# A change to a kernel

A Trainium2 kernel in raw Bass. Each change is traced through the code before it is run; then its result is given, and at the end why.

## The inputs

From the reference program:

~~~python
D_MODEL = 1024
BATCH = 1
SEQ = 256
DEPTH = 1
CHUNK = 64
N_HEADS_A = 16
HEAD_A = D_MODEL // N_HEADS_A
WIDTH_A = N_HEADS_A * HEAD_A
D_DECAY_LORA = 64
D_AAA_LORA = 64
D_GATE_LORA = 160
GN_EPS = 64e-5
SPLITS_A = (WIDTH_A, WIDTH_A, WIDTH_A, D_DECAY_LORA, D_AAA_LORA, D_GATE_LORA)
COLS_A = sum(SPLITS_A)
GMLP_CHUNK = 2 * CHUNK
N_GROUPS_B = 8
GROUP_B = 128
WIDTH_B = N_GROUPS_B * GROUP_B
LN_EPS = 1e-5
N_BRANCHES = 2
IN_COLS = COLS_A + 2 * WIDTH_B + N_BRANCHES * D_MODEL
N_EXPERTS = 32
TOP_K = 4
D_FF_EXPERT = D_MODEL
SWIGLU_LIMIT = 7.0
SWIGLU_ALPHA = 1.702
MOE_BLOCK = 128
RMS_EPS = 1e-5
kernel_name = "hybrid_rwkv7_gmlp_gated_moe_block"
_drawn_inputs = setup_inputs
def setup_inputs(seed: int = 0) -> dict:
    key = jax.random.key(seed)
    ks = jax.random.split(key, 32)
    L, D = DEPTH, D_MODEL
    f32 = jnp.float32
    def nrm(k, shape, scale):
        return jax.random.normal(k, shape, f32) * scale
    return {
        "x": jax.random.normal(ks[0], (BATCH, SEQ, D), f32),
        "norm1_g": 1.0 + nrm(ks[1], (L, D), 0.05),
        "w_in": nrm(ks[2], (L, D, IN_COLS), D ** -0.5),
        "b_gate": nrm(ks[3], (L, N_BRANCHES * D), 0.1),
        "time_mix": jax.random.uniform(ks[4], (L, COLS_A), f32),
        "w_decay_up": nrm(ks[5], (L, D_DECAY_LORA, WIDTH_A), D_DECAY_LORA ** -0.5),
        "w0": jax.random.uniform(ks[6], (L, WIDTH_A), f32, minval=-5.0, maxval=-1.0),
        "a_up": nrm(ks[7], (L, D_AAA_LORA, WIDTH_A), D_AAA_LORA ** -0.5),
        "a0": nrm(ks[8], (L, WIDTH_A), 0.1),
        "g_up": nrm(ks[9], (L, D_GATE_LORA, WIDTH_A), D_GATE_LORA ** -0.5),
        "k_k": 0.85 + nrm(ks[10], (L, WIDTH_A), 0.05),
        "k_a": 1.0 + nrm(ks[11], (L, WIDTH_A), 0.05),
        "r_k": nrm(ks[12], (L, WIDTH_A), 0.1),
        "gn_w": 1.0 + nrm(ks[13], (L, WIDTH_A), 0.05),
        "gn_b": nrm(ks[14], (L, WIDTH_A), 0.02),
        "ln_v_g": 1.0 + nrm(ks[15], (L, WIDTH_B), 0.05),
        "ln_v_b": nrm(ks[16], (L, WIDTH_B), 0.02),
        "w_spatial": nrm(ks[17], (L, N_GROUPS_B, GMLP_CHUNK, GMLP_CHUNK), GMLP_CHUNK ** -0.5),
        "b_spatial": 1.0 + nrm(ks[18], (L, N_GROUPS_B, GMLP_CHUNK), 0.1),
        "w_out": nrm(ks[19], (L, D, D), D ** -0.5),
        "norm2_g": 1.0 + nrm(ks[20], (L, D), 0.05),
        "w_router": nrm(ks[21], (L, D, N_EXPERTS), D ** -0.5),
        "b_router": nrm(ks[22], (L, N_EXPERTS), 0.01),
        "w_gate_up": nrm(ks[23], (L, N_EXPERTS, D, 2 * D_FF_EXPERT), D ** -0.5),
        "b_gate_up": nrm(ks[24], (L, N_EXPERTS, 2 * D_FF_EXPERT), 0.02),
        "w_down": nrm(ks[25], (L, N_EXPERTS, D_FF_EXPERT, D), D_FF_EXPERT ** -0.5),
        "b_down": nrm(ks[26], (L, N_EXPERTS, D), 0.02),
        "norm_f_g": 1.0 + nrm(ks[27], (D,), 0.05),
    }
def setup_inputs(seed=0):
    import zlib
    import numpy as np
    out = dict(_drawn_inputs(seed))
    spreads = {}
    factors = {'a0': 2.706, 'gn_b': 3.046, 'ln_v_b': 4.28, 'b_gate_up': 5.598, 'b_down': 6.461}
    for name, (base, spread) in spreads.items():
        noise = np.random.default_rng([zlib.crc32(name.encode()), seed]).standard_normal(out[name].shape)
        drawn = base * np.exp(spread * noise) if base else spread * noise
        out[name] = __import__('jax').numpy.asarray(drawn.astype(out[name].dtype))
    for name, factor in factors.items():
        out[name] = (out[name] * factor).astype(out[name].dtype)
    return out
~~~

## The kernel

This version passes the check below. Parts that the changes do not touch are left out, as marked.

~~~python
import numpy as np
import concourse.bass as bass
from concourse import mybir
from contextlib import ExitStack
T, D = 256, 1024
P = 128
KT = D // P
TB = T // P
HEADS, HD = 16, 64
CH = 64
NCH = T // CH
PAIRS = HEADS * NCH
LORA = 64
GLORA = 160
COLS_A = 3 * D + 2 * LORA + GLORA
GROUPS = 8
EXPERTS, TOPK = 32, 4
FF = D
# ... lines 19 to 53 left out
def build(nc, cst, x, norm1_g, w_in, b_gate, time_mix, w_decay_up, w0, a_up, a0, g_up, k_k, k_a, r_k,
# ... lines 55 to 57 left out
    ALU, ACT, AX = mybir.AluOpType, mybir.ActivationFunctionType, mybir.AxisListType
    V, S, G, E = nc.vector, nc.scalar, nc.gpsimd, nc.tensor
    MUL, ADD, SUB = ALU.mult, ALU.add, ALU.subtract
    ctx = ExitStack()
    with ctx:
        KB = 1024
# ... lines 64 to 68 left out
        class Map:
            def __init__(self, lo, hi):
                self.at, self.hi = lo, hi
            def take(self, name, cols, dt=fp32, parts=P):
                t = at(name, self.at, cols, dt, parts)
                self.at += -(-4 * cols // 32) * 32
                assert self.at <= self.hi, (name, self.at, self.hi)
                return t
        END = TOP - BASE
# ... lines 78 to 80 left out
        xacc = keep.take("xacc", TB * D)
        small = keep.take("small", 512)
        WBUF = keep.at
        wa = at("wa", WBUF, 8 * KT * P)
        wb = at("wb", WBUF, 2 * KT * 512)
        bc = at("bc", WBUF + 32 * KB, 4 * D)
        RING, PIECE = 6, 2 * FF
        ring = at("ring", WBUF, RING * PIECE)
        FRONT = WBUF + 48 * KB
# ... lines 90 to 93 left out
        bk = m.take("bk", PAIRS * HD)
        vtok = m.take("vtok", TB * D)
        sg = m.take("sg", 2 * T)
        bonus = m.take("bonus", TB * HEADS)
# ... lines 98 to 112 left out
        m2 = Map(m.at, END)
        vsb = m2.take("vsb", TB * D)
        mb = m2.take("mb", TB * D)
        LATE = m2.at
        al = m2.take("al", 1024)
        xl = m2.take("xl", 1024)
        prod = m2.take("prod", 1024)
        x1w = m2.take("x1w", PAIRS * 32, parts=CH)
        wsr = m2.take("wsr", GROUPS * P)
        wst = m2.take("wst", GROUPS * P)
        m3 = Map(LATE, END)
# ... lines 124 to 134 stand in the diff
        h2 = m4.take("h2", TB * D)
        lg, el, mask = (m4.take(n, TB * EXPERTS) for n in ("lg", "el", "mask"))
        mx = m4.take("mx", TB * 8)
        ix = m4.take("ix", TB * 8, u32)
# ... lines 139 to 147 stand in the diff
        h2h = m5.take("h2h", TB * D, f32r)
        h2l = m5.take("h2l", TB * D, f32r)
        posm = m5.take("posm", TB * EXPERTS)
        gate = m5.take("gate", TB * EXPERTS)
        npass = m5.take("npass", 8, i32)
        gs = m5.take("gs", 8)
        nf = m5.take("nf", D)
        m5 = Map(FRONT, FRONT + SPLIT)
# ... lines 156 to 175 left out
        def C(name, rows=slice(0, P)):
            a, n = CST[name]
            return cs_[rows, a:a + n]
# ... lines 179 to 182 left out
        scr_b = nc.dram_tensor("scr_b", [EXPERTS, 2, 2 * FF], f32r).ap()
        ps = ctx.enter_context(nc.psum_tensor("ps", [P, 8 * 512], fp32))
        def bank(b, lo=0, n=512, parts=slice(0, P)):
            return ps[parts, 512 * b + lo:512 * b + lo + n]
        def sem(name):
            return ctx.enter_context(nc.semaphore(name))
        stage_end = [sem(f"stage_end{i + 1}") for i in range(5)]
        misc = [sem(f"misc_loaded{i}") for i in range(2)]
        x_in = sem("x_in")
        wa_full = [sem(f"wa_full{i}") for i in range(8)]
        wb_full = [sem(f"wb_full{i}") for i in range(2)]
# ... lines 194 to 201 stand in the diff
                 "ug_ready up_done up_sig uv_v v_put vec_ps vec_ready vn_ready w1_done w1_out ws_in wst_copied wst_ps "
                 "wst_ready x1_ready x21_done x21_out x_st zeroed xe_ready xn_ready xrms xt_done xt_hi "
                 "xt_in xt_lo y_done y_hi y_lo y_out yc_ready yc_sq yvar z_copied zk_ready zr_ready zs_used").split()
        sm = {n: sem(n) for n in names}
        bias_in = sem("bias_in")
        ring_full = [sem(f"ring_full{i}") for i in range(RING)]
        ring_read = [sem(f"ring_read{i}") for i in range(RING)]
        class Chain:
            def __init__(self, eng, s):
                self.eng, self.s, self.n = eng, s, 0
            def __call__(self, ins):
                self.n += 1
                ins.then_inc(self.s, 1)
# ... lines 215 to 221 left out
        def meet(eng, k):
            eng.drain().then_inc(stage_end[k - 1], 1)
            eng.wait_ge(stage_end[k - 1], 4 if k < 4 else 5)
        block = ctx.enter_context(nc.Block())
        a_cols = [(3 * D, P), (3 * D + P, P), (3 * D + 2 * P, 32)]
        for c in range(KT):
            a_cols += [(D + c * P, P), (c * P, P), (2 * D + c * P, P)]
        NA = len(a_cols)
# ... lines 230 to 236 stand in the diff
        GU_SPLITS = KT - 1
        def passes(eng):
            return eng.value_load(npass[0:1, 0:1], min_val=1, max_val=T // SLOTS)
        def eno(p, e):
            return p * EXPERTS + e
        def ring_at(p, e, s):
            edge = isinstance(e, int)
            o = s if edge and e == 0 else s - 12 if edge and e == EXPERTS else s - 4
            return o % RING, p * (PER_PASS // RING) + 2 * e + (o // RING + 1)
        def split_no(p, e, s):
            before = sum(1 for i in range(s) if i not in UNSPLIT)
# ... lines 248 to 282 left out
        def _(sp):
            w_in_v = w_in[0].rearrange("(k p) n -> p k n", p=P)
            wa_v = wa[:, :].rearrange("p (s k n) -> p s k n", s=8, k=KT)
            wb_v = wb[:, :].rearrange("p (s k n) -> p s k n", s=2, k=KT)
# ... lines 287 to 295 left out
            for n in range(NBC + 2):
                if n >= 2:
                    sp.wait_ge(sm["pb_done"], 2 * (n - 1))
                src = w_in_v[:, :, b_cols[n]:b_cols[n] + 512] if n < NBC else w_out_v[:, :, 512 * (n - NBC):512 * (n - NBC + 1)]
# ... lines 300 to 321 left out
            for tb in range(TB):
                sp.dma_start(out[0, tb * P:(tb + 1) * P, :], xacc[:, tb * D:(tb + 1) * D]).then_inc(sm["stored"], 16)
            sp.wait_ge(sm["stored"], 32)
        @block.gpsimd
        def _(pool):
            nc.gpsimd.memset(vrow[0:VROWS, :], 0.0).then_inc(sm["zeroed"], 1)
            pool.wait_ge(sm["zeroed"], 1)
            def rows(name, src, n):
                r = VEC[name][0]
                pool.dma_start(vrow[r:r + n, :], src.rearrange("(r p) -> r p", p=P)).then_inc(misc[1], 16)
# ... lines 332 to 346 left out
            for half in range(2):
                h = slice(32 * half, 32 * half + 32)
                pool.dma_start(scr_a[half * PAIRS:(half + 1) * PAIRS].rearrange("l s t -> s l t"),
                               gup_v[h, :, h]).then_inc(sm["lanes_st"], 16)
            pool.wait_ge(sm["lanes_st"], 32)
            pool.dma_start(al[:, :], scr_a.rearrange("l s t -> l (s t)")).then_inc(sm["lanes_ld"], 16)
            pool.dma_start(wsr[:, :].rearrange("i (g j) -> i g j", g=GROUPS),
                           w_spatial[0].rearrange("g i j -> i g j")).then_inc(sm["ws_in"], 16)
            for i, src in enumerate((ln_v_g[0], ln_v_b[0], b_gate[0, 0:D], b_gate[0, D:2 * D])):
                pool.dma_start(bc[:, i * D:(i + 1) * D], src.partition_broadcast(P)).then_inc(sm["bc_in"], 16)
            pool.wait_ge(sm["lanes_done"], 1)
            pool.dma_start(scr_x.rearrange("l s t -> l (s t)"), xl[:, :]).then_inc(sm["x_st"], 16)
            pool.wait_ge(sm["x_st"], 16)
            for half in range(2):
                h = slice(32 * half, 32 * half + 32)
                pool.dma_start(gup_v[h, :, h], scr_x[half * PAIRS:(half + 1) * PAIRS].rearrange("l s t -> s l t")).then_inc(sm["xt_in"], 16)
# ... lines 363 to 371 stand in the diff
            pool.dma_start(bd[:, :], b_down[0]).then_inc(sm["late_in"], 16)
            pool.dma_start(bg[:, :], b_gate_up[0]).then_inc(sm["late_in"], 16)
            pool.wait_ge(sm["b_split"], 1)
            pool.dma_start(scr_b[:, 0, :], bgh[:, :]).then_inc(sm["b_st"], 16)
            pool.dma_start(scr_b[:, 1, :], bgl[:, :]).then_inc(sm["b_st"], 16)
            pool.wait_ge(sm["b_st"], 32)
            meet(pool, 4)
# ... lines 379 to 382 left out
            def bias(p, e):
# ... lines 384 to 390 left out
        def _(act):
# ... lines 392 to 394 left out
            for tb in range(TB):
                if tb:
                    act.wait_ge(sm["sumsq"], tb)
                act_(xj[:, :], xacc[:, tb * D:(tb + 1) * D], ACT.Square, accum_out=small[:, tb:tb + 1]).then_inc(sm["sumsq"], 1)
                own("sumsq")
            act.wait_ge(sm["sumsq"], 2)
            act.wait_ge(misc[0], 16)
            act.wait_ge(sm["eps_ready"], 1)
            act_(small[:, 2:4], small[:, 0:2], ACT.Sqrt, scale=1.0 / D, bias=small[:, 60:61]).then_inc(sm["xrms"], 1)
            own("xrms")
            n_z = [0]
            def zcopy(dst, rows=P):
                n = n_z[0]
                act.wait_ge(sm["proj_done"], n + 1)
                act_(dst[0:rows, 1:T + 1], bank(n % 2, 0, T, slice(0, rows)), ACT.Copy).then_inc(sm["z_copied"], 1)
# ... lines 410 to 415 left out
            act_(zs[0][0][0:LORA, :], zs[0][0][0:LORA, :], ACT.Tanh).then_inc(sm["lo_act"], 1)
# ... lines 417 to 419 left out
            act_(sg[0:32, T:2 * T], zs[0][2][0:32, :], ACT.Sigmoid).then_inc(sm["lo_act"], 1)
# ... lines 421 to 444 left out
            for c in range(KT):
# ... lines 446 to 454 left out
                act_(nrm[:, :], bank(2, 0, T), ACT.Sqrt).then_inc(sm["nrm_ready"], 1)
# ... lines 456 to 461 left out
                act_(inv[:, :], csum[:, :], ACT.Exp, scale=KAPPA).then_inc(sm["dec_ready"], 1)
# ... lines 463 to 467 left out
            act_(wst[:, :], ps[:, 4 * 512:6 * 512], ACT.Copy).then_inc(sm["wst_copied"], 1)
            own("wst_copied")
            for n in range(4):
                for tb in range(TB):
                    m_ = 2 * n + tb
                    act.wait_ge(sm["pb_done"], m_ + 1)
                    dst = (vsb if n < 2 else mb)[:, tb * D + 512 * (n % 2):tb * D + 512 * (n % 2) + 512]
                    act_(dst, bank(m_ % 4), ACT.Gelu).then_inc(sm["pb_out"], 1)
                    own("pb_out")
            for tb in range(TB):
                act.wait_ge(sm["ln_mean"], tb + 1)
                act_(al[:, :], vsb[:, tb * D:(tb + 1) * D], ACT.Square, accum_out=small[:, 10 + tb:11 + tb]).then_inc(sm["ln_sq"], 1)
                own("ln_sq")
                act.wait_ge(sm["ln_sq"], tb + 1)
            act_(small[:, 12:14], small[:, 10:12], ACT.Sqrt, scale=1.0 / D, bias=small[:, 61:62]).then_inc(sm["ln_sqrt"], 1)
            own("ln_sqrt")
            for n in range(4, 8):
                for tb in range(TB):
                    m_ = 2 * (n - 4) + tb
                    act.wait_ge(sm["gate_pre"], m_ + 1)
# ... lines 488 to 491 left out
                    else:
                        ga = vsb[:, tb * D + 512 * (n % 2):tb * D + 512 * (n % 2) + 512]
                        act_(ga, ga, ACT.Sigmoid).then_inc(sm["gate_sig"], 1)
                        own("gate_sig")
            for r in range(4):
                act.wait_ge(sm["w1_done"], r + 1)
                act_(x1w[32:64, r * 512:(r + 1) * 512], bank(4, 0, 512, slice(32, 64)), ACT.Copy).then_inc(sm["w1_out"], 1)
                own("w1_out")
            meet(act, 2)
            vt_odd = vtok[:, :].rearrange("p (b n) -> p b n", b=TB)
            for c in range(NCH):
# ... lines 503 to 557 stand in the diff
            tiles = lambda a: a.rearrange("p (k s) -> p k s", k=KT)
            def hi(p, e, s, u):
                if s in UNSPLIT:
                    return
                slot, fill = ring_at(p, e, s)
# ... lines 563 to 565 left out
                act_(wh[buf][:, :], ring[:, slot * PIECE:(slot + 1) * PIECE], ACT.Copy).then_inc(sm["hi_ready"], 1)
            def task(p, e, what, u):
                if what == "y":
                    act.wait_ge(sm["split_used"], last_down(p, e - 2) + NB)
                    act_(yh[:, :], ps[:, 4 * 512:6 * 512], ACT.Copy, scale=gs[:, (u - 2) % 4:(u - 2) % 4 + 1]).then_inc(sm["y_hi"], 1)
                if what == "at":
# ... lines 572 to 574 left out
                    act_(halves(as_)[:, :, 0, :], tiles(bank(6)), ACT.Copy).then_inc(sm["at_hi"], 1)
                if what == "ga":
                    act.wait_ge(sm["ga_done"], eno(p, e) + 2)
                    act_(xe[:, :], ps[0:SLOTS, 6 * 512:8 * 512], ACT.Copy).then_inc(sm["xe_ready"], 1)
                if what == "xt":
# ... lines 580 to 584 left out
                    act_(halves(xs[b])[:, :, 0, :], tiles(bank(6)), ACT.Copy).then_inc(sm["xt_hi"], 1)
                if what == "low":
                    act.wait_ge(sm["split_used"], last_gu(p, e) + NB)
                    act_(comb[SLOTS:P, :], ps[SLOTS:P, 0:4 * 512], ACT.Copy).then_inc(sm["cb_ready"], 1)
                if what == "glu":
                    act.wait_ge(sm["gc_ready"], eno(p, e) + 1)
                    act_(sgm[:, :], gc[:, :], ACT.Sigmoid, scale=ALPHA).then_inc(sm["sig_done"], 1)
            moe_steps(act, hi, task, PLAN_ACT)
            meet(act, 5)
            for tb in range(TB):
                act_(ring[:, 0:D], xacc[:, tb * D:(tb + 1) * D], ACT.Square, accum_out=small[:, 20 + tb:21 + tb]).then_inc(sm["sumsq"], 1)
                own("sumsq")
            act_(small[:, 22:24], small[:, 20:22], ACT.Sqrt, scale=1.0 / D, bias=small[:, 60:61]).then_inc(sm["xrms"], 1)
        @block.vector
        def _(dve):
# ... lines 600 to 602 left out
            V.memset(small[:, 62:63], GN_EPS).then_inc(sm["eps_ready"], 1)
# ... lines 604 to 624 left out
            def mix(src, dst, col, count, rows=P, done=None):
# ... lines 626 to 628 left out
                ins = V.scalar_tensor_tensor(dst[r, :], tmp[r, :], col[r, :], src[r, 1:T + 1], MUL, ADD)
# ... lines 630 to 689 left out
            dve.sem_inc(sm["lanes_done"], 1)
            dve.wait_ge(sm["wst_copied"], 1)
            V.tensor_tensor(wst[:, :].rearrange("p (g i) -> p g i", g=GROUPS), wst[:, :].rearrange("p (g i) -> p g i", g=GROUPS),
                            C("causal").unsqueeze(1).to_broadcast([P, GROUPS, P]), MUL).then_inc(sm["wst_ready"], 1)
            own("wst_ready")
            dve.wait_ge(sm["bc_in"], 64)
            dve.wait_ge(sm["pb_out"], 4)
            for tb in range(TB):
                v_ = vsb[:, tb * D:(tb + 1) * D]
                link(V.tensor_reduce(small[:, 14 + tb:15 + tb], v_, AX.X, ADD))
                link(V.tensor_scalar(small[:, 16 + tb:17 + tb], small[:, 14 + tb:15 + tb], 1.0 / D, None, MUL))
                V.tensor_scalar(v_, v_, small[:, 16 + tb:17 + tb], None, SUB).then_inc(sm["ln_mean"], 1)
                own("ln_mean")
            dve.wait_ge(sm["ln_sqrt"], 1)
            link(V.reciprocal(small[:, 18:20], small[:, 12:14]))
            for tb in range(TB):
                v_ = vsb[:, tb * D:(tb + 1) * D]
                link(V.scalar_tensor_tensor(v_, v_, small[:, 18 + tb:19 + tb], bc[:, 0:D], MUL, MUL))
                V.tensor_tensor(v_, v_, bc[:, D:2 * D], ADD).then_inc(sm["vn_ready"], 1)
# ... lines 709 to 718 left out
            for n in range(4, 8):
                for tb in range(TB):
                    m_ = 2 * n + tb
                    dve.wait_ge(sm["pb_done"], m_ + 1)
                    dst = (prod[:, (m_ % 2) * 512:(m_ % 2) * 512 + 512] if n < 6
                           else vsb[:, tb * D + 512 * (n % 2):tb * D + 512 * (n % 2) + 512])
                    bias = bc[:, (3 if n < 6 else 2) * D + 512 * (n % 2):(3 if n < 6 else 2) * D + 512 * (n % 2) + 512]
                    V.tensor_tensor(dst, bank(m_ % 4), bias, ADD).then_inc(sm["gate_pre"], 1)
                    own("gate_pre")
                    if n < 6:
                        dve.wait_ge(sm["gate_sig"], m_ - 8 + 1)
# ... lines 730 to 735 left out
            for r in range(4):
                dve.wait_ge(sm["x21_done"], r + 1)
                V.tensor_copy(gup_q[0:32, 16 * r:16 * r + 16, 32:64],
                              bank(5, 0, 512, slice(0, 32)).rearrange("s (q t) -> s q t", q=16)).then_inc(sm["x21_out"], 1)
                own("x21_out")
            meet(dve, 2)
# ... lines 742 to 747 stand in the diff
                    if c:
                        dve.wait_ge(sm["y_done"], 2 * c)
                    V.tensor_copy(uv[0:CH, g * 512:(g + 1) * 512], bank(2 + g, 0, 512, slice(0, CH))).then_inc(sm["u_out"], 1)
                    own("u_out")
                if c == NCH - 1:
                    break
                for g in range(2):
# ... lines 755 to 817 stand in the diff
                link(V.max_index(i8, m8, lg[:, e_]))
# ... lines 819 to 833 stand in the diff
            link(V.reduce_max(small[:, 40:41], bank(1, 128, EXPERTS), AX.X))
            link(V.tensor_scalar(small[:, 41:42], small[:, 40:41], SLOTS + 0.5, 1.0, ALU.is_gt, ADD))
            for k in range(2, T // SLOTS):
                link(V.scalar_tensor_tensor(small[:, 41:42], small[:, 40:41], k * SLOTS + 0.5, small[:, 41:42], ALU.is_gt, ADD))
            link(V.tensor_copy(npass[:, 0:1], small[:, 41:42]))
            dve.wait_ge(sm["gt_ps"], 1)
            V.tensor_copy(gt[:, :], bank(7, 0, T, slice(0, EXPERTS))).then_inc(sm["gt_ready"], 1)
            own("gt_ready")
            dve.wait_ge(sm["bd_done"], 1)
            V.tensor_tensor(xacc[:, :], xacc[:, :], ps[:, 2 * 512:6 * 512], ADD).then_inc(sm["sc_added"], 1)
# ... lines 844 to 849 left out
            def lo(p, e, s, u):
# ... lines 851 to 854 left out
                dve.wait_ge(sm["hi_ready"], split_no(p, e, s) + 1)
                V.tensor_tensor(wl[buf][:, :], ring[:, slot * PIECE:(slot + 1) * PIECE], wh[buf][:, :].bitcast(fp32), SUB).then_inc(ring_read[slot], 1)
            def task(p, e, what, u):
# ... lines 858 to 867 left out
                if what == "y":
                    dve.wait_ge(sm["y_hi"], n - 1)
                    V.scalar_tensor_tensor(yl[:, :], ps[:, 4 * 512:6 * 512], gs[:, (u - 2) % 4:(u - 2) % 4 + 1],
                                           yh[:, :].bitcast(fp32), MUL, SUB).then_inc(sm["y_lo"], 1)
                if what in ("sc0", "sc1"):
# ... lines 873 to 876 left out
                    V.tensor_tensor(o, o, ps[:, 6 * 512:8 * 512], ADD).then_inc(sm["sc_added"], 1)
                if what == "at":
                    dve.wait_ge(sm["at_hi"], n)
                    V.tensor_tensor(halves(as_)[:, :, 1, :], tiles(bank(6)), halves(as_)[:, :, 0, :].bitcast(fp32), SUB).then_inc(sm["at_lo"], 1)
                if what == "xt":
                    dve.wait_ge(sm["xt_hi"], n + 2)
                    b = (u + 1) % 2
                    V.tensor_tensor(halves(xs[b])[:, :, 1, :], tiles(bank(6)), halves(xs[b])[:, :, 0, :].bitcast(fp32), SUB).then_inc(sm["xt_lo"], 1)
                if what == "glu":
# ... lines 886 to 888 left out
                    V.tensor_scalar(uc[:, :], pairs[:, 1, :], LIMIT, -LIMIT, ALU.min, ALU.max).then_inc(sm["gu_read"], 1)
                if what == "act":
                    dve.wait_ge(sm["gu_read"], n + 1)
                    V.scalar_tensor_tensor(uc[:, :], uc[:, :], 1.0, gc[:, :], ADD, MUL).then_inc(sm["ug_ready"], 1)
                    dve.wait_ge(sm["ug_ready"], n)
                    dve.wait_ge(sm["sig_done"], n)
                    V.tensor_tensor(acts[:, :], uc[:, :], sgm[:, :], MUL).then_inc(sm["act_ready"], 1)
                if what == "next":
                    V.tensor_scalar(posm[:, :], posm[:, :], float(-SLOTS), None, ADD).then_inc(sm["pos_moved"], 1)
            dve.sem_inc(sm["pos_moved"], 1)
            dve.sem_inc(sm["gu_read"], 1)
# ... lines 900 to 906 stand in the diff
                V.scalar_tensor_tensor(o, o, small[:, 24 + tb:25 + tb], nf[:, :], MUL, MUL).then_inc(sm["fin_ready"], 1)
        @block.tensor
        def _(pe):
            mm, tr = E.matmul, E.transpose
            ident = C("ident")
# ... lines 912 to 914 left out
            tr(bank(4, 0, VROWS), vrow[0:VROWS, :], ident[0:VROWS, 0:VROWS]).then_inc(sm["vec_ps"], 1)
            for tb in range(TB):
# ... lines 917 to 919 left out
                last.then_inc(sm["h_ps"], 1)
            wa_v = wa[:, :].rearrange("p (s k n) -> p s k n", s=8, k=KT)
            pe.wait_ge(sm["h_ready"], 2)
# ... lines 923 to 932 left out
            pe.wait_ge(sm["lo_act"], 1)
# ... lines 934 to 940 left out
            pe.wait_ge(sm["lo_act"], 2)
            def products(c):
                b = c % 2
                pe.wait_ge(sm["feat_ready"], c + 1)
                if c:
                    pe.wait_ge(sm["gram_out"], c)
# ... lines 947 to 950 left out
                last.then_inc(sm["gram_done"], 1)
# ... lines 952 to 974 left out
            wb_v = wb[:, :].rearrange("p (s k n) -> p s k n", s=2, k=KT)
            def chunk(n, lhs, free, b0=None):
                pe.wait_ge(wb_full[n % 2], 16 * (n // 2 + 1))
                for tb in range(TB):
                    m_ = 2 * n + tb
                    free(m_)
                    for k in range(KT):
                        last = mm(bank(m_ % 4), lhs[:, k, tb * P:(tb + 1) * P], wb_v[:, n % 2, k, :], start=k == 0, stop=k == KT - 1)
                    last.then_inc(sm["pb_done"], 1)
            def out_free(m_):
                if m_ >= 12:
                    pe.wait_ge(sm["gate_pre"], m_ - 12 + 1)
                elif m_ >= 4:
                    pe.wait_ge(sm["pb_out"], m_ - 4 + 1)
# ... lines 989 to 1005 left out
            for r in range(4):
                if r:
                    pe.wait_ge(sm["x21_out"], r)
                for q in range(16):
                    pr = 16 * r + q
                    last = mm(bank(4, 32 * q, 32, slice(32, 64)), gup_q[0:32, pr, 32:64], x1w[0:32, pr * 32:(pr + 1) * 32], start=True, stop=True)
                last.then_inc(sm["w1_done"], 1)
                pe.wait_ge(sm["w1_out"], r + 1)
                for q in range(16):
                    pr = 16 * r + q
# ... lines 1016 to 1024 stand in the diff
                        pe.wait_ge(sm["r_out"], 2 * (c - 1) + g + 1)
                    for i in range(8):
                        h = 8 * g + i
                        q = h * NCH + c
                        last = mm(bank(g, i * HD, HD, slice(0, CH)), arg[:, q * P:q * P + CH], zst[:, c * D + h * HD:c * D + (h + 1) * HD], start=True, stop=True)
# ... lines 1030 to 1037 stand in the diff
                        last = mm(bank(2 + g, i * HD, HD, slice(0, CH)), gup[:, q * P:q * P + CH], rhs[:, h * HD:(h + 1) * HD], start=True, stop=True)
                    last.then_inc(sm["u_done"], 1)
                pe.wait_ge(sm["uv_v"], c + 1)
                for g in range(2):
# ... lines 1042 to 1053 stand in the diff
                for g in range(2):
                    for i in range(8):
                        h = 8 * g + i
                        q = h * NCH + c
                        o = bank(6 + g, i * HD, HD, slice(y0, y0 + CH))
# ... lines 1059 to 1097 stand in the diff
            mm(bank(1, EXPERTS, EXPERTS), C("before"), m1_, start=True, stop=False)
            mm(bank(1, EXPERTS, EXPERTS), C("ones"), m0, start=False, stop=True)
            mm(bank(1, 128, EXPERTS), C("ones"), m0, start=True, stop=False)
            mm(bank(1, 128, EXPERTS), C("ones"), m1_, start=False, stop=True).then_inc(sm["pos_done"], 1)
            pe.wait_ge(sm["gate_ready"], 2)
            for tb in range(TB):
                last = tr(bank(7, tb * P, P, slice(0, EXPERTS)), gate[:, tb * EXPERTS:(tb + 1) * EXPERTS], ident)
            last.then_inc(sm["gt_ps"], 1)
            pe.wait_ge(sm["gt_ready"], 1)
# ... lines 1107 to 1116 left out
            pe.wait_ge(sm["mrg_ready"], 1)
# ... lines 1118 to 1123 left out
            def step(p, e, s, u):
                slot, fill = ring_at(p, e, s)
                buf = split_buf(e, s, u)
                if s == 0:
                    ne = eno(p, e)
                    pe.wait_ge(sm["gu_read"], ne + 1)
# ... lines 1130 to 1227 left out
~~~

## The check

Each version is built for the chip and then run in the instruction-level simulator with its race detector on. The run must end, and the outputs must be finite and agree with the reference within bounds. A version can fail by a data race, a semaphore race, a deadlock, NaN or inf, wrong values, a read of memory that it has not written, or a refusal by the build. The simulator fills memory that was never written with NaN and refuses most reads of bytes that still belong to an earlier tile.

## Change 1, to the kernel above

~~~diff
--- before.py
+++ after.py
@@ -124,11 +124,15 @@
         zst = m3.take("zst", NCH * HEADS * HD)
         uv = m3.take("uv", HEADS * HD)
         rhs = m3.take("rhs", HEADS * HD, parts=CH)
+        gu1 = m3.take("gu1", D)
+        gu2 = bc[0:32, 3 * D:4 * D]
+        yt = zst[:, 0:D]
         ysb = at("ysb", FRONT, TB * D)
-        m4 = Map(FRONT + 8 * KB, FRONT + 88 * KB)
-        gu1 = m4.take("gu1", D)
-        gu2 = m4.take("gu2", D, parts=32)
-        yt = m4.take("yt", D)
+        m4 = Map(FRONT + 8 * KB, FRONT + 64 * KB)
+        bg = m4.take("bg", 2 * FF, parts=EXPERTS)
+        bgh = m4.take("bgh", 2 * FF, f32r, parts=EXPERTS)
+        bgl = m4.take("bgl", 2 * FF, f32r, parts=EXPERTS)
+        m4 = Map(FRONT + 64 * KB, FRONT + 88 * KB)
         mT = m4.take("mT", KT * T)
         wr = m4.take("wr", KT * EXPERTS)
         br = m4.take("br", EXPERTS, parts=1)
@@ -139,9 +143,6 @@
         ixf = m4.take("ixf", TB * 8)
         bd = m4.take("bd", D, parts=EXPERTS)
         gt = m4.take("gt", T, parts=EXPERTS)
-        bg = m4.take("bg", 2 * FF, parts=EXPERTS)
-        bgh = m4.take("bgh", 2 * FF, f32r, parts=EXPERTS)
-        bgl = m4.take("bgl", 2 * FF, f32r, parts=EXPERTS)
         NB = 4
         SPLIT = 118 * KB
         m5 = Map(FRONT + SPLIT, END)
@@ -194,8 +195,8 @@
         dve_chain, act_chain = sem("dve_chain"), sem("act_chain")
         names = ("act_ready arg_top at_done at_hi at_lo b_hi b_split b_st bc_in bd_done comb_used cb_ready csum_ready dec_ready "
                  "e_out eps_ready feat_ready fin_ready ga_done gate_pre gate_ready gate_sig gc_ready "
-                 "glora_done gn_sqrt gram_done gram_out gt_ps gt_ready gu_read mrg_ready  h2_hi h2_ps h2_ready "
-                 "h_ps h_ready hi_ready lanes_done lanes_ld lanes_st late_in lg_done ln_mean ln_sq ln_sqrt lo_act "
+                 "glora_done glora_out gn_sqrt gram_done gram_out gt_ps gt_ready gu_read mrg_ready  h2_hi h2_ps h2_ready "
+                 "h_ps h_ready hi_ready lanes_done lanes_ld lanes_st late_in gu_in lg_done ln_mean ln_sq ln_sqrt lo_act "
                  "lo_mixed mT_ready m_ps m_ready mask_ready neg_max nf_in norm_done nrm_ready o_out oh_ready "
                  "ones_ready pads pb_done pb_out split_used pos_done pos_moved proj_done q_ready r_done r_out s_done "
                  "s_out sc_added sc_done sig_done sp_done sp_out sq_ready stored sumsq tr_done tr_out u_done u_out "
@@ -230,7 +231,7 @@
         b_cols = [COLS_A + D, COLS_A + D + 512, COLS_A, COLS_A + 512,
                   COLS_A + 3 * D, COLS_A + 3 * D + 512, COLS_A + 2 * D, COLS_A + 2 * D + 512]
         NBC = len(b_cols)
-        UNSPLIT = (5, 9)
+        UNSPLIT = (2, 9)
         GU_UNSPLIT, DOWN_UNSPLIT = UNSPLIT
         PER_PASS = EXPERTS * 12
         SPLITS = 12 - len(UNSPLIT)
@@ -363,9 +364,9 @@
             meet(pool, 2)
             for i, src in enumerate((gn_w[0], gn_b[0], norm2_g[0])):
                 pool.dma_start(bc[:, i * D:(i + 1) * D], src.partition_broadcast(P)).then_inc(sm["bc_in"], 16)
-            meet(pool, 3)
-            pool.dma_start(gu1[:, :], g_up[0, 0:P, :]).then_inc(sm["late_in"], 16)
-            pool.dma_start(gu2[:, :], g_up[0, P:GLORA, :]).then_inc(sm["late_in"], 16)
+            pool.dma_start(gu1[:, :], g_up[0, 0:P, :]).then_inc(sm["gu_in"], 16)
+            pool.dma_start(gu2, g_up[0, P:GLORA, :]).then_inc(sm["gu_in"], 16)
+            pool.wait_ge(sm["y_done"], 2 * NCH)
             pool.dma_start(wr[:, :].rearrange("p (k n) -> p k n", k=KT),
                            w_router[0].rearrange("(k p) n -> p k n", p=P)).then_inc(sm["late_in"], 16)
             pool.dma_start(br[:, :], b_router).then_inc(sm["late_in"], 16)
@@ -503,55 +504,65 @@
                 rows = slice(CH * (c % 2), CH * (c % 2) + CH)
                 act_(zst[CH:P, c * D:(c + 1) * D], vt_odd[rows, c // 2, :], ACT.Copy).then_inc(sm["v_put"], 1)
                 own("v_put")
+            def gn_square(tb):
+                act.wait_ge(sm["yc_ready"], tb + 1)
+                act_(yt, ysb[:, tb * D:(tb + 1) * D], ACT.Square).then_inc(sm["yc_sq"], 1)
+                own("yc_sq")
+            def gn_root(tb):
+                act.wait_ge(sm["yvar"], tb + 1)
+                act_(small[:, 80 + 16 * tb:96 + 16 * tb], small[:, 112 + 16 * tb:128 + 16 * tb], ACT.Sqrt, scale=1.0 / HD, bias=small[:, 62:63]).then_inc(sm["gn_sqrt"], 1)
+                own("gn_sqrt")
             for c in range(NCH):
                 if c:
                     act.wait_ge(sm["y_done"], 2 * c)
-                act.wait_ge(sm["v_put"], NCH)
                 act_(uv[CH:P, :], zst[CH:P, c * D:(c + 1) * D], ACT.Copy).then_inc(sm["uv_v"], 1)
                 own("uv_v")
                 for g in range(2):
                     act.wait_ge(sm["r_done"], 2 * c + g + 1)
                     act_(rhs[:, g * 512:(g + 1) * 512], bank(g, 0, 512, slice(0, CH)), ACT.Copy).then_inc(sm["r_out"], 1)
                     own("r_out")
+                if c == 2:
+                    gn_square(0)
+                if c == 3:
+                    gn_root(0)
                 if c % 2:
                     act.wait_ge(sm["y_done"], 2 * c + 2)
                     act_(ysb[:, (c // 2) * D:(c // 2 + 1) * D], ps[:, 6 * 512:8 * 512], ACT.Copy).then_inc(sm["y_out"], 1)
                     own("y_out")
-            meet(act, 3)
-            for tb in range(TB):
-                act.wait_ge(sm["yc_ready"], tb + 1)
-                act_(yt[:, :], ysb[:, tb * D:(tb + 1) * D], ACT.Square).then_inc(sm["yc_sq"], 1)
-                own("yc_sq")
-                act.wait_ge(sm["yvar"], tb + 1)
-                act_(small[:, 80 + 16 * tb:96 + 16 * tb], small[:, 112 + 16 * tb:128 + 16 * tb], ACT.Sqrt, scale=1.0 / HD, bias=small[:, 62:63]).then_inc(sm["gn_sqrt"], 1)
-                own("gn_sqrt")
-            act.wait_ge(sm["late_in"], 96)
-            act_(bgh[:, :], bg[:, :], ACT.Copy).then_inc(sm["b_hi"], 1)
-            own("b_hi")
-            for tb in range(TB):
-                act.wait_ge(sm["m_ps"], tb + 1)
+            def turned(tb, src_ready):
+                act.wait_ge(sm[src_ready], tb + 1)
                 act_(mT[:, :].rearrange("p (k t) -> p k t", k=KT)[:, :, tb * P:(tb + 1) * P],
                      ps[:, 4 * 512:6 * 512].rearrange("p (k t) -> p k t", k=KT), ACT.Copy).then_inc(sm["mT_ready"], 1)
                 own("mT_ready")
-            for tb in range(TB):
-                act.wait_ge(sm["o_out"], 4)
-                act_(yt[:, :], xacc[:, tb * D:(tb + 1) * D], ACT.Square, accum_out=small[:, 20 + tb:21 + tb]).then_inc(sm["sumsq"], 1)
+            def x2_root(tb):
+                act.wait_ge(sm["o_out"], 2 * tb + 2)
+                act_(yt, xacc[:, tb * D:(tb + 1) * D], ACT.Square, accum_out=small[:, 20 + tb:21 + tb]).then_inc(sm["sumsq"], 1)
                 own("sumsq")
-            act_(small[:, 22:24], small[:, 20:22], ACT.Sqrt, scale=1.0 / D, bias=small[:, 60:61]).then_inc(sm["xrms"], 1)
-            own("xrms")
-            for tb in range(TB):
-                act.wait_ge(sm["h2_ps"], tb + 1)
-                act_(mT[:, :].rearrange("p (k t) -> p k t", k=KT)[:, :, tb * P:(tb + 1) * P],
-                     ps[:, 4 * 512:6 * 512].rearrange("p (k t) -> p k t", k=KT), ACT.Copy).then_inc(sm["mT_ready"], 1)
-                own("mT_ready")
-            for tb in range(TB):
+                act_(small[:, 22 + tb:23 + tb], small[:, 20 + tb:21 + tb], ACT.Sqrt, scale=1.0 / D, bias=small[:, 60:61]).then_inc(sm["xrms"], 1)
+                own("xrms")
+            def h2_high(tb):
                 act_(h2h[:, tb * D:(tb + 1) * D], h2[:, tb * D:(tb + 1) * D], ACT.Copy).then_inc(sm["h2_hi"], 1)
                 own("h2_hi")
-            for tb in range(TB):
+            def exponent(tb):
                 act.wait_ge(sm["neg_max"], tb + 1)
                 e_ = slice(tb * EXPERTS, (tb + 1) * EXPERTS)
                 act_(el[:, e_], lg[:, e_], ACT.Exp, bias=small[:, 30 + tb:31 + tb]).then_inc(sm["e_out"], 1)
                 own("e_out")
+            gn_square(1)
+            turned(0, "m_ps")
+            gn_root(1)
+            act.wait_ge(sm["late_in"], 64)
+            act_(bgh[:, :], bg[:, :], ACT.Copy).then_inc(sm["b_hi"], 1)
+            own("b_hi")
+            turned(1, "m_ps")
+            x2_root(0)
+            turned(0, "h2_ps")
+            h2_high(0)
+            x2_root(1)
+            exponent(0)
+            turned(1, "h2_ps")
+            h2_high(1)
+            exponent(1)
             meet(act, 4)
             act_(mrg[:, :], C("merge"), ACT.Copy).then_inc(sm["mrg_ready"], 1)
             halves = lambda t: t[:, :].rearrange("p (k two s) -> p k two s", k=KT, two=2)
@@ -742,6 +753,41 @@
             for g in range(2):
                 V.memset(zst[0:HD, g * 512:(g + 1) * 512], 0.0).then_inc(sm["s_out"], 1)
                 own("s_out")
+            h3 = lambda a: a.rearrange("p (h i) -> p h i", h=HEADS)
+            per_head = lambda a: a.unsqueeze(2).to_broadcast([P, HEADS, HD])
+            def extras(tb):
+                v_ = vtok[:, tb * D:(tb + 1) * D]
+                if tb == 0:
+                    dve.wait_ge(sm["v_put"], NCH)
+                    dve.wait_ge(sm["bc_in"], 112)
+                link(V.tensor_tensor(h3(v_), h3(v_), per_head(bonus[:, tb * HEADS:(tb + 1) * HEADS]), MUL))
+                link(V.tensor_tensor(v_, v_, bc[:, D:2 * D], ADD))
+                dve.wait_ge(sm["glora_done"], tb + 1)
+                g_ = vsb[:, tb * D:(tb + 1) * D]
+                V.tensor_tensor(g_, g_, ps[:, 4 * 512:6 * 512], MUL).then_inc(sm["glora_out"], 1)
+                own("glora_out")
+            mean = small[:, 144:160]
+            def gn_centre(tb):
+                y = ysb[:, tb * D:(tb + 1) * D]
+                dve.wait_ge(sm["y_out"], tb + 1)
+                link(V.tensor_reduce(mean, h3(y), AX.X, ADD))
+                link(V.tensor_scalar(mean, mean, 1.0 / HD, None, MUL))
+                V.tensor_tensor(h3(y), h3(y), per_head(mean), SUB).then_inc(sm["yc_ready"], 1)
+                own("yc_ready")
+            def gn_var(tb):
+                dve.wait_ge(sm["yc_sq"], tb + 1)
+                V.tensor_reduce(small[:, 112 + 16 * tb:128 + 16 * tb], h3(yt), AX.X, ADD).then_inc(sm["yvar"], 1)
+                own("yvar")
+            def gn_rest(tb):
+                y, std = ysb[:, tb * D:(tb + 1) * D], small[:, 80 + 16 * tb:96 + 16 * tb]
+                link(V.tensor_tensor(y, y, bc[:, 0:D], MUL))
+                dve.wait_ge(sm["gn_sqrt"], tb + 1)
+                link(V.reciprocal(std, std))
+                link(V.tensor_tensor(h3(y), h3(y), per_head(std), MUL))
+                link(V.tensor_tensor(y, y, vtok[:, tb * D:(tb + 1) * D], ADD))
+                link(V.tensor_tensor(y, y, vsb[:, tb * D:(tb + 1) * D], MUL))
+                V.tensor_tensor(y, y, mb[:, tb * D:(tb + 1) * D], ADD).then_inc(sm["m_ready"], 1)
+                own("m_ready")
             for c in range(NCH):
                 for g in range(2):
                     dve.wait_ge(sm["u_done"], 2 * c + g + 1)
@@ -755,63 +801,40 @@
                     dve.wait_ge(sm["s_done"], 2 * c + g + 1)
                     s_in = zst[0:HD, c * D + g * 512:c * D + (g + 1) * 512]
                     s_out = zst[0:HD, (c + 1) * D + g * 512:(c + 1) * D + (g + 1) * 512]
-                    link(V.tensor_tensor(s_out, bank(4 + g, 0, 512, slice(0, HD)), s_in, ADD))
+                    link(V.tensor_tensor(s_out, bank(2 + g, 0, 512, slice(0, HD)), s_in, ADD))
                     pl = plast[:, :].rearrange("j (h c) -> j h c", c=NCH)[:, 8 * g:8 * g + 8, c]
                     so = s_out.rearrange("j (h i) -> j h i", h=8)
                     V.tensor_tensor(so, so, pl.unsqueeze(2).to_broadcast([HD, 8, HD]), MUL).then_inc(sm["s_out"], 1)
                     own("s_out")
-            meet(dve, 3)
-            h3 = lambda a: a.rearrange("p (h i) -> p h i", h=HEADS)
-            per_head = lambda a: a.unsqueeze(2).to_broadcast([P, HEADS, HD])
-            dve.wait_ge(sm["bc_in"], 112)
-            dve.wait_ge(sm["late_in"], 96)
-            for tb in range(TB):
-                y = ysb[:, tb * D:(tb + 1) * D]
-                mean, var, std = small[:, 144:160], small[:, 112 + 16 * tb:128 + 16 * tb], small[:, 80 + 16 * tb:96 + 16 * tb]
-                link(V.tensor_reduce(mean, h3(y), AX.X, ADD))
-                link(V.tensor_scalar(mean, mean, 1.0 / HD, None, MUL))
-                V.tensor_tensor(h3(y), h3(y), per_head(mean), SUB).then_inc(sm["yc_ready"], 1)
-                own("yc_ready")
-                dve.wait_ge(sm["yc_sq"], tb + 1)
-                V.tensor_reduce(var, h3(yt[:, :]), AX.X, ADD).then_inc(sm["yvar"], 1)
-                own("yvar")
-                dve.wait_ge(sm["gn_sqrt"], tb + 1)
-                link(V.reciprocal(std, std))
-                link(V.tensor_tensor(h3(y), h3(y), per_head(std), MUL))
-                link(V.tensor_tensor(y, y, bc[:, 0:D], MUL))
-                link(V.tensor_tensor(y, y, bc[:, D:2 * D], ADD))
-                v_ = vtok[:, tb * D:(tb + 1) * D]
-                link(V.tensor_tensor(h3(v_), h3(v_), per_head(bonus[:, tb * HEADS:(tb + 1) * HEADS]), MUL))
-                link(V.tensor_tensor(y, y, v_, ADD))
-                dve.wait_ge(sm["glora_done"], tb + 1)
-                link(V.tensor_tensor(y, y, ps[:, tb * 1024:(tb + 1) * 1024], MUL))
-                link(V.tensor_tensor(y, y, vsb[:, tb * D:(tb + 1) * D], MUL))
-                V.tensor_tensor(y, y, mb[:, tb * D:(tb + 1) * D], ADD).then_inc(sm["m_ready"], 1)
-                own("m_ready")
-            dve.wait_ge(sm["b_hi"], 1)
-            V.tensor_tensor(bgl[:, :], bg[:, :], bgh[:, :].bitcast(fp32), SUB).then_inc(sm["b_split"], 1)
-            own("b_split")
-            for i in range(4):
-                half, tb = i // 2, i % 2
-                dve.wait_ge(sm["pb_done"], 2 * NBC + i + 1)
-                o = xacc[:, tb * D + 512 * half:tb * D + 512 * half + 512]
-                V.tensor_tensor(o, o, bank(i), ADD).then_inc(sm["o_out"], 1)
-                own("o_out")
-            dve.wait_ge(sm["xrms"], 2)
-            link(V.reciprocal(small[:, 24:26], small[:, 22:24]))
-            for tb in range(TB):
+                if c < 2:
+                    extras(c)
+                else:
+                    gn_centre(0)
+            gn_var(0)
+            gn_rest(0)
+            gn_centre(1)
+            gn_var(1)
+            gn_rest(1)
+            def x2(tb):
+                for half in range(2):
+                    dve.wait_ge(sm["pb_done"], 2 * NBC + 2 * tb + half + 1)
+                    o = xacc[:, tb * D + 512 * half:tb * D + 512 * half + 512]
+                    V.tensor_tensor(o, o, bank(2 * tb + half), ADD).then_inc(sm["o_out"], 1)
+                    own("o_out")
+                dve.wait_ge(sm["xrms"], 2 + tb)
+                link(V.reciprocal(small[:, 24 + tb:25 + tb], small[:, 22 + tb:23 + tb]))
                 V.scalar_tensor_tensor(h2[:, tb * D:(tb + 1) * D], xacc[:, tb * D:(tb + 1) * D], small[:, 24 + tb:25 + tb],
                                        bc[:, 2 * D:3 * D], MUL, MUL).then_inc(sm["h2_ready"], 1)
                 own("h2_ready")
-            for tb in range(TB):
+            def h2_low(tb):
                 dve.wait_ge(sm["h2_hi"], tb + 1)
                 c_ = slice(tb * D, (tb + 1) * D)
                 link(V.tensor_tensor(h2l[:, c_], h2[:, c_], h2h[:, c_].bitcast(fp32), SUB))
-            for tb in range(TB):
+            def top4(tb):
                 e_ = slice(tb * EXPERTS, (tb + 1) * EXPERTS)
                 m8, i8, f8 = mx[:, 8 * tb:8 * tb + 8], ix[:, 8 * tb:8 * tb + 8], ixf[:, 8 * tb:8 * tb + 8]
                 dve.wait_ge(sm["lg_done"], tb + 1)
-                link(V.tensor_copy(lg[:, e_], bank(6 * tb, 0, EXPERTS)))
+                link(V.tensor_copy(lg[:, e_], bank(6 + tb, 0, EXPERTS)))
                 link(V.max(m8, lg[:, e_]))
                 V.tensor_scalar(small[:, 30 + tb:31 + tb], m8[:, 0:1], -1.0, None, MUL).then_inc(sm["neg_max"], 1)
                 own("neg_max")
@@ -819,15 +842,27 @@
                 link(V.tensor_copy(f8, i8))
                 link(V.tensor_scalar(mask[:, e_], C("iota_exp"), f8[:, 0:1], None, ALU.is_equal))
                 for k in range(1, TOPK):
-                    ins = V.scalar_tensor_tensor(mask[:, e_], C("iota_exp"), f8[:, k:k + 1], mask[:, e_], ALU.is_equal, ADD)
-                    link(ins)
+                    link(V.scalar_tensor_tensor(mask[:, e_], C("iota_exp"), f8[:, k:k + 1], mask[:, e_], ALU.is_equal, ADD))
                 dve.sem_inc(sm["mask_ready"], 1)
+            def gates(tb):
+                e_ = slice(tb * EXPERTS, (tb + 1) * EXPERTS)
                 dve.wait_ge(sm["e_out"], tb + 1)
                 link(V.tensor_tensor(el[:, e_], el[:, e_], mask[:, e_], MUL))
                 link(V.tensor_reduce(small[:, 32 + tb:33 + tb], el[:, e_], AX.X, ADD))
                 link(V.reciprocal(small[:, 34 + tb:35 + tb], small[:, 32 + tb:33 + tb]))
                 V.tensor_scalar(gate[:, e_], el[:, e_], small[:, 34 + tb:35 + tb], None, MUL).then_inc(sm["gate_ready"], 1)
                 own("gate_ready")
+            x2(0)
+            dve.wait_ge(sm["b_hi"], 1)
+            V.tensor_tensor(bgl[:, :], bg[:, :], bgh[:, :].bitcast(fp32), SUB).then_inc(sm["b_split"], 1)
+            own("b_split")
+            h2_low(0)
+            top4(0)
+            x2(1)
+            gates(0)
+            top4(1)
+            gates(1)
+            h2_low(1)
             dve.wait_ge(sm["pos_done"], 1)
             link(V.scalar_tensor_tensor(posm[:, :], bank(1, 0, TB * EXPERTS), 1.0, mask[:, :], ADD, MUL))
             link(V.tensor_scalar(posm[:, :], posm[:, :], -1.0, None, ADD))
@@ -900,7 +935,7 @@
             moe_steps(dve, lo, task, PLAN_DVE)
             meet(dve, 5)
             dve.wait_ge(sm["nf_in"], 16)
-            dve.wait_ge(sm["xrms"], 3)
+            dve.wait_ge(sm["xrms"], 4)
             link(V.reciprocal(small[:, 24:26], small[:, 22:24]))
             for tb in range(TB):
                 o = xacc[:, tb * D:(tb + 1) * D]
@@ -1016,9 +1051,18 @@
                     last = mm(bank(5, 32 * q, 32, slice(0, 32)), x1w[32:64, pr * 32:(pr + 1) * 32], gup_q[32:64, pr, 32:64], start=True, stop=True)
                 last.then_inc(sm["x21_done"], 1)
             meet(pe, 2)
-            pe.wait_ge(sm["v_put"], NCH)
+            def glora(tb):
+                if tb:
+                    pe.wait_ge(sm["glora_out"], tb)
+                pe.wait_ge(sm["gu_in"], 32)
+                for half in range(2):
+                    o = bank(4 + half)
+                    mm(o, sg[:, tb * P:(tb + 1) * P], gu1[:, 512 * half:512 * half + 512], start=True, stop=False)
+                    last = mm(o, sg[0:32, T + tb * P:T + (tb + 1) * P], gu2[:, 512 * half:512 * half + 512], start=False, stop=True)
+                last.then_inc(sm["glora_done"], 1)
             for c in range(NCH):
                 y0 = CH * (c % 2)
+                pe.wait_ge(sm["v_put"], c + 1)
                 for g in range(2):
                     pe.wait_ge(sm["s_out"], 2 * c + g + 1)
                     if c:
@@ -1030,8 +1074,6 @@
                     last.then_inc(sm["r_done"], 1)
                 for g in range(2):
                     pe.wait_ge(sm["r_out"], 2 * c + g + 1)
-                    if c:
-                        pe.wait_ge(sm["u_out"], 2 * (c - 1) + g + 1)
                     for i in range(8):
                         h = 8 * g + i
                         q = h * NCH + c
@@ -1042,12 +1084,10 @@
                     pe.wait_ge(sm["u_out"], 2 * c + g + 1)
                     if c == NCH - 1:
                         continue
-                    if c:
-                        pe.wait_ge(sm["s_out"], 2 * c + g + 1)
                     for i in range(8):
                         h = 8 * g + i
                         q = h * NCH + c
-                        last = mm(bank(4 + g, i * HD, HD, slice(0, HD)), bk[:, q * HD:(q + 1) * HD], uv[:, h * HD:(h + 1) * HD], start=True, stop=True)
+                        last = mm(bank(2 + g, i * HD, HD, slice(0, HD)), bk[:, q * HD:(q + 1) * HD], uv[:, h * HD:(h + 1) * HD], start=True, stop=True)
                     last.then_inc(sm["s_done"], 1)
                 if c == 2:
                     pe.wait_ge(sm["y_out"], 1)
@@ -1059,39 +1099,41 @@
                         mm(o, arg[:, q * P + CH:(q + 1) * P], zst[:, c * D + h * HD:c * D + (h + 1) * HD], start=True, stop=False)
                         last = mm(o, gup[:, q * P + CH:(q + 1) * P], uv[0:CH, h * HD:(h + 1) * HD], start=False, stop=True)
                     last.then_inc(sm["y_done"], 1)
-            meet(pe, 3)
-            pe.wait_ge(sm["late_in"], 96)
-            for tb in range(TB):
-                for half in range(2):
-                    o = bank(2 * tb + half)
-                    mm(o, sg[:, tb * P:(tb + 1) * P], gu1[:, 512 * half:512 * half + 512], start=True, stop=False)
-                    last = mm(o, sg[0:32, T + tb * P:T + (tb + 1) * P], gu2[:, 512 * half:512 * half + 512], start=False, stop=True)
-                last.then_inc(sm["glora_done"], 1)
-            for tb in range(TB):
-                pe.wait_ge(sm["m_ready"], tb + 1)
-                if tb:
-                    pe.wait_ge(sm["mT_ready"], tb)
+                if c < 2:
+                    glora(c)
+            mv = mT[:, :].rearrange("p (k t) -> p k t", k=KT)
+            def turn_block(src, tb, ready, n, done):
+                pe.wait_ge(sm[ready], tb + 1)
+                if n:
+                    pe.wait_ge(sm["mT_ready"], n)
                 for k in range(KT):
-                    last = tr(ps[:, 4 * 512 + k * P:4 * 512 + (k + 1) * P], ysb[:, tb * D + k * P:tb * D + (k + 1) * P], ident)
-                last.then_inc(sm["m_ps"], 1)
-            pe.wait_ge(sm["mT_ready"], 2)
-            mv = mT[:, :].rearrange("p (k t) -> p k t", k=KT)
-            for n in range(NBC, NBC + 2):
-                chunk(n, mv, lambda m_: None)
-            for tb in range(TB):
-                pe.wait_ge(sm["h2_ready"], tb + 1)
-                if tb:
-                    pe.wait_ge(sm["mT_ready"], 3)
+                    last = tr(ps[:, 4 * 512 + k * P:4 * 512 + (k + 1) * P], src[:, tb * D + k * P:tb * D + (k + 1) * P], ident)
+                last.then_inc(sm[done], 1)
+            def project_out(tb, half):
+                n = NBC + half
+                pe.wait_ge(wb_full[n % 2], 16 * (n // 2 + 1))
+                pe.wait_ge(sm["mT_ready"], tb + 1)
                 for k in range(KT):
-                    last = tr(ps[:, 4 * 512 + k * P:4 * 512 + (k + 1) * P], h2[:, tb * D + k * P:tb * D + (k + 1) * P], ident)
-                last.then_inc(sm["h2_ps"], 1)
-            for tb in range(TB):
+                    last = mm(bank(2 * tb + half), mv[:, k, tb * P:(tb + 1) * P], wb_v[:, n % 2, k, :], start=k == 0, stop=k == KT - 1)
+                last.then_inc(sm["pb_done"], 1)
+            def logits(tb):
                 pe.wait_ge(sm["mT_ready"], 2 + tb + 1)
-                o = bank(6 * tb, 0, EXPERTS)
+                pe.wait_ge(sm["late_in"], 64)
+                o = bank(6 + tb, 0, EXPERTS)
                 mm(o, C("ones")[0:1, :], br[:, :], start=True, stop=False)
                 for k in range(KT):
                     last = mm(o, mv[:, k, tb * P:(tb + 1) * P], wr[:, k * EXPERTS:(k + 1) * EXPERTS], start=False, stop=k == KT - 1)
                 last.then_inc(sm["lg_done"], 1)
+            turn_block(ysb, 0, "m_ready", 0, "m_ps")
+            for half in range(2):
+                project_out(0, half)
+            turn_block(ysb, 1, "m_ready", 1, "m_ps")
+            project_out(1, 0)
+            turn_block(h2, 0, "h2_ready", 2, "h2_ps")
+            logits(0)
+            project_out(1, 1)
+            turn_block(h2, 1, "h2_ready", 3, "h2_ps")
+            logits(1)
             pe.wait_ge(sm["mask_ready"], 2)
             m0, m1_ = mask[:, 0:EXPERTS], mask[:, EXPERTS:2 * EXPERTS]
             mm(bank(1, 0, EXPERTS), C("before"), m0, start=True, stop=True)
~~~

### Trace

1. The diff, hunk by hunk.
- Layout: `gu1` joins `m3`; `gu2` becomes `bc[0:32, 3 * D:4 * D]`; `yt` becomes `zst[:, 0:D]`; `bg/bgh/bgl` take FRONT+8 KB on; `mT`, `wr`, `br`, `h2`, `lg`… take FRONT+64 to 88 KB.
- Semaphores `glora_out` and `gu_in` are new.
- `UNSPLIT` goes from (5, 9) to (2, 9).
- Pool: `meet(pool, 3)` goes; `gu_in` loads; a wait for `y_done` 8.
- ACT: helper functions; group norm placed inside the chunk loop; `meet(act, 3)` gone.
- DVE: `extras`, `gn_*`, state update from banks 2/3, a new tail order; final `xrms` wait 4.
- PE: `glora` in banks 4/5 inside the loop, states in banks 2/3, a new tail with logits in banks 6/7.

2. Barrier. `meet(..., 3)` is removed from Pool, ACT, DVE and PE, the four that `4 if k < 4 else 5` counts. Any use by SP of that semaphore is in left-out lines. The printed removals agree.

3. Counts. `late_in` has wr, br, bd, bg: 4 × 16 = 64, as waited. `gu_in` is 32. `bc_in` is 64 + 48 = 112. `xrms` goes 1 in front, 2 and 3 in `x2_root`, 4 at the end; the waits `2 + tb` and 4 agree. `pb_done` is 16 before `project_out`, then 17 to 20 in the order (0,0), (0,1), (1,0), (1,1); `x2` waits 17, 18 and 19, 20. All close.

4. Chunk loop, c = 0. PE waits `v_put` 1 and `s_out` 1, 2, then does r into banks 0/1. ACT copies to `rhs`, PE does u into banks 2/3, DVE copies u out. PE waits `u_out` 1 before the state write into bank 2, so the bank has been read. DVE reads the state and increments `s_out` 3, 4. At c = 1 the u write to banks 2/3 follows PE's `s_out` 3, 4 waits in the r loop, which replace the removed waits. PSUM is ordered.

5. `glora(0)` follows y at c = 0, and DVE's `extras(0)` waits `glora_done` 1. `glora(1)` waits `glora_out` 1 before rewriting banks 4/5. The in-place write to `vtok` waits `v_put` 4, so ACT has copied it. `turn_block(ysb, 0, ...)` waits `m_ready` 1, which DVE reaches after `extras(1)`. Banks 4/5 close.

6. c = 2 and 3. ACT releases `r_out` 5, 6 before `gn_square(0)` waits `yc_ready` 1; DVE gives that after the states of c = 2, needing nothing later from ACT. At c = 3 ACT gives `r_out` 7, 8, then `gn_root(0)` waits `yvar` 1. DVE breaks after u of c = 3 and runs `gn_var(0)`. PE needs no further ACT work for that u. No cycle.

7. Does `yt` in `zst[:, 0:D]` overwrite live state? `gn_square(0)` follows `yc_ready` 1, hence `y_out` 1, hence `y_done` 4. The c = 0 reads by PE are finished, since the Trainium skill on the tensor engine says matmuls complete in program order. DVE's c = 0 state read is earlier on its own chain. Closed for the loop.

8. The Pool loads into FRONT+8 to 88 KB wait `y_done` 8, the last matmul reading `arg` and `gup`; `bk` was last read at c = 2. `mT` and `h2` are written later. `gu1` lands at LATE + 24 KB, on `wst`, after `meet(pool, 2)`. Second `m4`: mT 8192 + wr 1024 + br 128 + h2 8192 + lg/el/mask 768 + mx/ix/ixf 192 + bd 4096 + gt 1024 = 23616 bytes of 24576. It fits.

9. Tail order. PE: turn m0, project (0,0), (0,1), turn m1, project (1,0), turn h2 0, logits 0, project (1,1), turn h2 1, logits 1. ACT: square 1, turned m0, root 1, b_hi, turned m1, x2_root 0, turned h2 0, h2_high 0, x2_root 1, exponent 0, and so on. DVE: `x2(0)`, b_split, `h2_low(0)`, `top4(0)`, `x2(1)`, `gates(0)`, `top4(1)`. `x2_root(1)` needs `o_out` 4, which needs `pb_done` 20; PE gets there after logits 0, which needs `mT_ready` 3, given before ACT waits. No deadlock. The `mT` rewrite of block 0 waits `h2_ps` 1, after both block-0 projections.

10. Does `yt` meet the new owners of its bytes in this tail? `h2h` is the first take of `m5 = Map(FRONT + SPLIT, END)`, SPLIT = 118 KB, so it starts at FRONT + 118 KB. `yt` starts at LATE, which is `m2.at` after vsb and mb (16 KB) above `m.at`.

11. Where is LATE? The opening takes of `m` are left out, but printed uses bound them. `arg[:, q * P:...]` and `gup[:, q * P:...]` run to q = 63: 8192 columns, 32 KB each. `ysb` at FRONT takes 8 KB and its first 4 KB are written at c = 1 while both are still read, so a dead tile, likely of 8 KB, stands first in `m` (four left-out lines suit a map, one 8 KB tile, `arg` and `gup`). Then bk 16, vtok 8, sg 2, bonus 128 bytes. `arg`, `gup` and bk end at 8 + 32 + 32 + 16 = 88 KB, exactly the `m4` limit that spares vtok. So `m.at` is at least 98 KB + 128 bytes, and LATE at least 114 KB + 128.

12. `yt` is 4 KB, so it ends at FRONT + 118 KB + 128 bytes or more. At least its last 32 columns lie on the first 32 columns of `h2h`. Any `plast` take widens this.

13. Timing of that overlap. `h2_high(0)` writes `h2h[:, 0:D]`; then `x2_root(1)` does `act_(yt, xacc[:, tb * D:(tb + 1) * D], ACT.Square, ...)`, which overwrites the first columns of `h2h` with squares of `xacc` of block 1. Nothing rewrites `h2h` block 0 afterwards. Both writes are on ACT, with `own("h2_hi")` between. DVE's `h2_low(0)` reads `h2h` before `x2(1)` gives `o_out` 4, so it sees the right values and nothing races. `h2l` is right while `h2h` is wrong.

14. Before the change `yt` lay at FRONT + 8 KB + in `m4`, away from `h2h`. Now the MoE input of tokens 0 to 127 has 32 or more of 1024 features replaced by finite squares. These feed the gather for every expert chosen. The router uses `h2`, so routing is right and the error is in expert values.

15. `UNSPLIT` (2, 9): the printed `split_no` and `hi` treat the numbers generically; the PE and plan lines are left out and show no fault here.

16. Forecast. The ordering and counts close. The certain fault on every schedule is the ACT scratch write over `h2h`: ordered, finite, and large against an accurate hi/lo split. The remaining doubt is the left-out start of `m`. Wrong values are expected.

Verdict before the run: it gives wrong values (chance of passing: 17 in 100).

### Result

The version read memory that it had not written, or went out of bounds.

~~~text
RuntimeError: Attempt to read data for sbuf tensor h2h_127 (id: 84) accessed memory that's potentially conflicting with
  - zst_107 (line 68, 
~~~

## Trying a fix

Step 13 found this fault: `h2h_127` in the message is the tile read, and `zst_107` the owner of `yt`, which `x2_root(1)` writes. The message is cut after "line 68,". `x2_root` needs scratch clear of `h2h`; both calls move, while group norm keeps `yt`.

~~~diff
--- before.py
+++ after.py
@@ -133,4 +133,5 @@
         bgh = m4.take("bgh", 2 * FF, f32r, parts=EXPERTS)
         bgl = m4.take("bgl", 2 * FF, f32r, parts=EXPERTS)
+        x2sq = m4.take("x2sq", D)
         m4 = Map(FRONT + 64 * KB, FRONT + 88 * KB)
         mT = m4.take("mT", KT * T)
@@ -537,5 +538,5 @@
             def x2_root(tb):
                 act.wait_ge(sm["o_out"], 2 * tb + 2)
-                act_(yt, xacc[:, tb * D:(tb + 1) * D], ACT.Square, accum_out=small[:, 20 + tb:21 + tb]).then_inc(sm["sumsq"], 1)
+                act_(x2sq[:, :], xacc[:, tb * D:(tb + 1) * D], ACT.Square, accum_out=small[:, 20 + tb:21 + tb]).then_inc(sm["sumsq"], 1)
                 own("sumsq")
                 act_(small[:, 22 + tb:23 + tb], small[:, 20 + tb:21 + tb], ACT.Sqrt, scale=1.0 / D, bias=small[:, 60:61]).then_inc(sm["xrms"], 1)
~~~

`x2sq` takes FRONT + 32 to 36 KB, inside a map that ends at 64 KB. Its first write follows ACT's wait for `y_done` 8, so the matmul reads of `arg` and `gup` are over, and the MoE tiles likely come after `meet(act, 4)`. The last `yt` use precedes the first `h2h` write. No count changes. The doubt is a second fault in the left-out ring loads or expert steps, such as one from the new `UNSPLIT`. Chance of passing: 83 in 100.

The patched version passed the check.

The pass confirms that the refused read is gone and that no further fault shows in the left-out ring loads or expert steps, the doubt of the forecast; the patched version was not run on a chip. The patch cures the fault: the squares no longer reach `h2h`. It adds no wait, moves no work and gives up nothing of the change; group norm keeps `yt` in `zst`. It costs 4 KB that the first `m4` had free.

## Why change 1 failed

The deciding rule is the check's refusal of a read whose bytes belong to another tensor; it comes from the check's text and the message. Before the change, `gu1` and `gu2` came first in `m4`, so `yt` lay at FRONT + 16 to 20 KB, far below `h2h` at FRONT + 118 KB. On a chip the ordered writes would equally overwrite `h2h`, so the expert inputs gathered from it would be wrong; this was not run. That gather stands in left-out lines, and the cut message does not name the refused instruction: the printed `h2_low(0)` reads `h2h` before the overwrite.

The trace in hindsight. The trace found the cause in steps 10 to 13. The forecast of step 16 is false: "Wrong values are expected." It treated the overlap as finite data reaching the comparison, and never tested it against the rule, printed under the check, that the simulator "refuses most reads of bytes that still belong to an earlier tile". Steps 13 and 14 already had the needed facts: bytes written under `zst` after `h2h`, then read under `h2h`. Applying that rule gives the memory-read failure, which stops the run before any comparison.

Step 11's lower bound rests on an inferred 8 KB tile; the message confirms that `zst` and `h2h` meet, not the exact width. Step 8's "`gu1` lands at LATE + 24 KB" holds: `zst` is 4 × 16 × 64 × 4 bytes = 16 KB, `uv` and `rhs` 4 KB each, and `wst` starts there too because `al`, `xl`, `prod`, `x1w` and `wsr` take 4 + 4 + 4 + 8 + 4 KB. Steps 9 and 15, which found no deadlock and no fault in `UNSPLIT`, are consistent with the pass of the patched version.

To carry over. When a scratch alias is moved onto a tensor whose bytes a later map reuses, compare each late write's address with the new owner's writes and reads; where the old tensor wrote the bytes last, this simulator refuses most reads under the new name before values are compared.
